# A change to a kernel

A Trainium2 kernel in raw Bass. Each change is traced through the code before it is run; then its result is given, and at the end why.

## The inputs

From the reference program:

~~~python
D_MODEL = 1024
BATCH = 1
SEQ = 256
DEPTH = 2
N_MEM = 256
HEAD_DIM = 64
EPS = 1e-6
MASK_VALUE = -1e9
LB_FLOOR = 1e-30
FOX_W = D_MODEL // 4
FOX_H = FOX_W // HEAD_DIM
FOX_BLOCK = 128
HG_W = D_MODEL // 4
HG_H = HG_W // HEAD_DIM
HG_K = HEAD_DIM
HG_V = HEAD_DIM
HG_CHUNK = 64
M2_W = D_MODEL // 2
M2_P = HEAD_DIM
M2_H = M2_W // M2_P
M2_G = 2
M2_N = 128
M2_CONV = 4
M2_CHUNK = 128
M2_CONV_CH = M2_W + 2 * M2_G * M2_N
D_MIX = FOX_W + HG_W + M2_W
IN_SPLITS = (FOX_W, FOX_W, FOX_W, FOX_H, HG_W, HG_W, HG_W, HG_W, M2_W, M2_CONV_CH, M2_H)
D_IN = 3 * FOX_W + FOX_H + 4 * HG_W + M2_W + M2_CONV_CH + M2_H
XA_H = 4
XA_D = D_MODEL // XA_H
D_FF = 128 * ((8 * D_MODEL // 3 + 127) // 128)
N_EXPERTS = 8
TOP_K = 2
MOE_BLOCK = 128
N_DENSE = (DEPTH + 1) // 2
N_MOE = DEPTH // 2
kernel_name = 'hybrid_fox_hgrn2_ssd_moe_trunk'
~~~

The reference program's inputs, by name, type and shape:

~~~text
x: float32 [1, 256, 1024]
mem: float32 [1, 256, 1024]
mix_norm_w: float32 [2, 1024]
w_in: float32 [2, 1024, 3340]
fox_f_bias: float32 [2, 4]
fox_norm_w: float32 [2, 256]
hg_lb_raw: float32 [2, 256]
hg_norm_w: float32 [2, 256]
m2_conv_w: float32 [2, 4, 1024]
m2_conv_b: float32 [2, 1024]
m2_dt_bias: float32 [2, 8]
m2_a_log: float32 [2, 8]
m2_d: float32 [2, 8]
m2_norm_w: float32 [2, 512]
w_out: float32 [2, 1024, 1024]
xa_norm_w: float32 [2, 1024]
xa_mem_norm_w: float32 [2, 1024]
xa_w_q: float32 [2, 1024, 1024]
xa_w_kv: float32 [2, 1024, 2048]
xa_w_o: float32 [2, 1024, 1024]
ffn_norm_w: float32 [2, 1024]
ffn_w1: float32 [1, 1024, 5632]
ffn_w2: float32 [1, 2816, 1024]
moe_router: float32 [1, 1024, 8]
moe_w1: float32 [1, 8, 1024, 5632]
moe_w2: float32 [1, 8, 2816, 1024]
final_norm_w: float32 [1024]
~~~

## The kernel

This version passes the check below. Parts that the changes do not touch are left out, as marked.

~~~python
from contextlib import ExitStack
import numpy as np
import concourse.bass as bass
from concourse import mybir
ALU = mybir.AluOpType
ACT = mybir.ActivationFunctionType
F32 = mybir.dt.float32
F32R = mybir.dt.float32r
U32 = mybir.dt.uint32
AX = mybir.AxisListType
P = 128
D = 1024
S = 256
NT = S // P
KT = D // P
# ... lines 16 to 18 left out
NE = 8
DH = 64
FOX_H, HG_H, M2_H = 4, 4, 8
EPS = 1e-6
# ... lines 23 to 29 left out
GATES = 256 + FOX_H + M2_H
RING = 4
XRING = 6
HRING = 3
# ... lines 34 to 38 left out
FFN_CHUNKS = W1_CHUNKS + W2_CHUNKS
PROJ = (("gate_small", "R"), ("hq_hf", "T"), ("fq_fk", "T"), ("fv_hi", "R"), ("xbc0", "T"), ("xbc1", "T"),
        ("z", "R"), ("xk0", "T"), ("xk1", "T"), ("xv0", "R"), ("out0", "R"), ("out1", "R"), ("xv1", "R"),
# ... lines 42 to 57 left out
for _name, _w in (("lb_raw", 4), ("router", KT * NE), ("final_w", D)):
    PCOL[_name] = (_n, _n + _w)
    _n += _w
NPAR = _n
# ... lines 62 to 68 stand in the diff
def constants():
# ... lines 70 to 79 stand in the diff
    masks = [r[:, None] == r[None, :]]
    for half in LEVELS:
        same = (r[:, None] // (2 * half)) == (r[None, :] // (2 * half))
        masks.append(same & ((r[:, None] // half) % 2 == 0) & ((r[None, :] // half) % 2 == 1))
    return np.stack(masks, axis=1).astype(np.uint32).reshape(P, -1)
def build(nc, x, mem, par, con, lvl, lin_w, ffn_w, out):
    groups = []
    for layer in range(DEPTH):
# ... lines 88 to 95 left out
    def chunk0(layer, name=None):
        base = layer * (LIN_CHUNKS + FFN_CHUNKS)
        return base + (LIN_CHUNKS if name is None else CIDX[name, 0])
    def last_chunk(layer, name):
        return layer * (LIN_CHUNKS + FFN_CHUNKS) + CIDX[name, 1]
    MOE0 = chunk0(1)
# ... lines 102 to 104 left out
    with ExitStack() as ctx:
        def sb(name, shape, dt=F32):
            return ctx.enter_context(nc.sbuf_tensor(name, shape, dt))[:]
        def sem(name):
            return ctx.enter_context(nc.semaphore(name))
# ... lines 110 to 126 left out
        kX = kvX[:, 0:2 * D].rearrange("p (k s) -> p k s", k=KT)
# ... lines 128 to 137 left out
        def carve(at, *shape):
            n = int(np.prod(shape))
            assert at + n <= ARENA, at + n
            v = arena[:, at:at + n]
            if len(shape) == 1:
                return v
            names = "abcd"[:len(shape)]
            return v.rearrange(f"p ({' '.join(names)}) -> p {' '.join(names)}",
                               **{c: s for c, s in zip(names[1:], shape[1:])})
        def const(name):
            return consts[:, CCOL[name][0]:CCOL[name][1]]
        def par_(name, layer=None):
# ... lines 150 to 171 left out
        Ql = carve(14368, 2, 2 * S)
        Kl = carve(15392, 2, 2 * S)
        ScT = carve(16416, FOX_H * NT, P)
        Mm = carve(8736, M2_H, 3 * P)
# ... lines 176 to 183 stand in the diff
        memrows = carve(8736, NT, D)
        qX = carve(0, KT, S)
        Px = carve(2048, 4 * NT, S)
        PTx = carve(11264, 4, 2, S)
        hTh, hTl = (over(name, at, NF * S).rearrange("p (f s) -> p f s", f=NF)
                    for name, at in (("hTh", 0), ("hTl", NF * S)))
# ... lines 190 to 194 left out
        xhTh, xhTl = (over(name, at, NF * P).rearrange("p (f s) -> p f s", f=NF)
                      for name, at in (("xhTh", 0), ("xhTl", NF * P)))
        xnh, xnl = (over(name, at, NT * D).rearrange("p (t d) -> p t d", t=NT)
                    for name, at in (("xnh", 2 * NF * P), ("xnl", 2 * NF * P + NT * D)))
# ... lines 199 to 208 left out
        X12, AX12, EX12, Z12, ZZ12, PO12, SP12, A12 = (
# ... lines 210 to 235 left out
        pb = ctx.enter_context(nc.psum_tensor("pb", [P, 8, 512], F32))[:]
# ... lines 237 to 255 left out
        ss_ready = sem("ss_ready")
# ... lines 257 to 286 left out
        hg_sel = sem("hg_sel")
        hg_wide = sem("hg_wide")
        hg_o = sem("hg_o")
        hg_ok = sem("hg_ok")
# ... lines 291 to 298 stand in the diff
        q_half = sem("q_half")
        xa_lg = sem("xa_lg")
        xa_max = sem("xa_max")
        xa_p = sem("xa_p")
# ... lines 303 to 345 left out
        def projected(eng, name, layer):
            eng.wait_ge(w_used, last_chunk(layer, name) + 1)
# ... lines 348 to 400 left out
        def _(pool):
            pool.wait_ge(first_in, 32)
            roots = [0]
            def root(cols):
                pool.wait_ge(ss_ready, roots[0] + 1)
                roots[0] += 1
                ss, rs = (v.rearrange("p (t c) -> p t c", c=10)[:, :, cols] for v in (ssq, rstd))
# ... lines 408 to 410 left out
            def root_rows():
                pool.wait_ge(ss_ready, roots[0] + 1)
# ... lines 413 to 415 left out
            def exponents(layer, lv):
# ... lines 417 to 437 left out
                nc.gpsimd.tensor_tensor(e[:, :, 1, 64:P], c[:, :, 1, 64:P],
                                        c[:, :, 1, 63:64].to_broadcast([P, 2, 64]), ALU.add).then_inc(pool_c, 1)
                pool.wait_ge(pool_c, layer + 1)
                nc.gpsimd.tensor_tensor(e[:, :, 0, 0:64], e[:, :, 0, 0:64], end, ALU.add).then_inc(hg_d, 1)
            def root_tile(t):
                pool.wait_ge(ss_ready, roots[0] + 1)
# ... lines 444 to 463 left out
        def _(act):
            split, squares = [0], [0]
            def split_to(n):
                while split[0] <= min(n, MOE0 - 1):
                    m = split[0]
                    act.wait_ge(slot_loaded[m % RING], 16 * (m // RING + 1))
                    if m >= HRING:
                        act.wait_ge(w_used, m - HRING + 1)
                    c = slice(0, width(m))
                    nc.scalar.activation(whi[:, m % HRING, c], raw[:, m % RING, c], ACT.Copy).then_inc(hi_ready, 1)
                    split[0] += 1
            def after(name, layer):
                split_to(last_chunk(layer, name) + HRING)
# ... lines 477 to 489 left out
            def normalise_tile(t, root):
                act.wait_ge(rs_ready, root)
                nc.scalar.activation(xn[:, t, :], h[:, t, :], ACT.Copy, scale=rstd[:, t:t + 1]).then_inc(xn_act, 1)
            def turn_out(no, dst, w, parts=range(4)):
                for b in parts:
                    act.wait_ge(turned, no + b + 1)
                    for i in range(2):
                        k = 2 * b + i
                        ins = nc.scalar.activation(dst[:, k, :], pb[:, turn_bank(no, b), i * S:(i + 1) * S], ACT.Copy,
                                                   scale=w[:, k:k + 1])
                    ins.then_inc(xT_hi, 1)
            def turn_out_tile(layer, what, w, t, parts=range(4)):
                for b in parts:
                    act.wait_ge(turned, turn_no(layer, what) + 4 * t + b + 1)
                    for i in range(2):
                        k = 2 * b + i
                        ins = nc.scalar.activation(xTh[:, k, t * P:(t + 1) * P],
                                                   pb[:, tile_bank(what, t, b), i * P:(i + 1) * P], ACT.Copy,
                                                   scale=w[:, k:k + 1])
                    ins.then_inc(xT_hi, 1)
            def take(name, layer, *ops):
                after(name, layer)
                projected(act, name, layer)
                b = bank(name, layer)
                for dst, a, z, func, scale, one in ops:
                    src = pb[:, b:b + 2, a:z] if one is None else pb[:, b + one, a:z]
                    ins = nc.scalar.activation(dst, src, func, scale=scale)
                ins.then_inc(lin_act, 1)
            def first_chunk(p, c):
                act.wait_ge(x_loaded[c], 16 * (1 + p * NE * FFN_CHUNKS // XRING))
                act.wait_ge(w_used, moe_chunk(p) + c - HRING + 1)
                nc.scalar.activation(whi[:, (MOE0 + c) % HRING, :], xraw_slots[c], ACT.Copy).then_inc(hi_ready, 1)
            def cols(ap):
                return ap.rearrange("p a s -> p (a s)")
            def tiles(ap):
                return ap.rearrange("p (b a) s -> p b (a s)", b=2)
            for layer in range(DEPTH):
                mix_w, gate0 = par_("mix_w", layer), chunk0(layer, PROJ[0][0])
                if layer == 0:
                    act.wait_ge(lbx_ready, 1)
                    nc.scalar.activation(lbe, lbe, ACT.Exp).then_inc(lbx_ready, 1)
# ... lines 531 to 536 left out
                else:
# ... lines 538 to 542 left out
                    act.wait_ge(w_used, chunk0(0) + FFN_CHUNKS)
# ... lines 544 to 549 left out
                if layer == 0:
                    act.wait_ge(tables_in, 32)
                    nc.scalar.activation(router_parts[:, :, 0, :], par_("router").rearrange("p (k e) -> p k e", e=NE),
                                         ACT.Copy).then_inc(router_split, 1)
# ... lines 554 to 557 left out
                for dst, odd, at in ((Qf, 0, 64), (Qf, 1, 0), (Kf, 0, 96), (Kf, 1, 32)):
                    rows = slice(at, at + 32)
                    unit = const("ident")[rows, at:at + 1].unsqueeze(2).to_broadcast([32, FOX_H // 2, S])
                    ins = nc.scalar.activation(dst[rows, odd:FOX_H:2, :], unit, ACT.Copy)
# ... lines 562 to 564 left out
                nc.scalar.activation(aexp, par_("a_log", layer), ACT.Exp)
                nc.scalar.activation(EX12, AX12, ACT.Exp, scale=-1.0).then_inc(e12_ready, 1)
                act.wait_ge(lin_act, evac_count(("hq_hf", layer)))
                nc.scalar.activation(hr, cols(hfT), ACT.Exp, scale=-1.0).then_inc(hg_e, 1)
                after("fq_fk", layer)
                projected(act, "fq_fk", layer)
                for one, dst, scale in ((0, Qf, DH ** -0.5), (1, Kf, 1.0)):
                    src = pb[:, bank("fq_fk", layer) + one, :].rearrange("p (a s) -> p a s", a=FOX_H // 2)
                    for odd in range(2):
                        r = slice(DH * odd, DH * odd + DH)
                        ins = nc.scalar.activation(dst[r, odd:FOX_H:2, :], src[r], ACT.Copy, scale=scale)
                ins.then_inc(lin_act, 1)
                turn_out(turn_no(layer, "mem"), memTh, par_("mem_w", layer))
                split_to(last_chunk(layer, "fv_hi") + 1)
                act.wait_ge(fox_c, layer + 1)
                sums = pb[:, 4, :].rearrange("p (a s) -> p a s", a=FOX_H // 2)
                for dst, odd, at in ((Kf, 1, 0), (Qf, 1, 32), (Kf, 0, 64), (Qf, 0, 96)):
                    rows = slice(at, at + 32)
                    ins = nc.scalar.activation(dst[rows, odd:FOX_H:2, :], sums[rows], ACT.Copy)
                ins.then_inc(fox_rows, 1)
                take("fv_hi", layer, (vtok, 0, 512, ACT.Copy, 1.0, None))
# ... lines 586 to 588 left out
                for hd in range(FOX_H):
                    for t in range(NT):
                        a, z = (0, P) if t == 0 else (P, 3 * P)
                        i = t * FOX_H + hd
# ... lines 593 to 598 stand in the diff
                    for b in range(2):
                        ins = nc.scalar.activation(
                            xraw[:, 4 * i + 2 * b:4 * i + 2 * b + 2, 3:],
                            pb[:, bank(f"xbc{i}", layer) + b, :].rearrange("p (a s) -> p a s", a=2), ACT.Copy)
                    ins.then_inc(lin_act, 1)
                def last_tap(i):
                    cw, cb = par_("conv_w", layer), par_("conv_b", layer)
                    act.wait_ge(lin_act, evac_count((f"xbc{i}", layer)))
                    for c in range(4 * i, 4 * i + 4):
                        ins = nc.scalar.activation(xcv[:, c, :], xraw[:, c, 3:3 + S], ACT.Identity,
                                                   scale=cw[:, 4 * c + 3:4 * c + 4], bias=cb[:, c:c + 1])
# ... lines 610 to 614 left out
                split_to(chunk0(layer, "xbc1") + HRING)
                def select_wide(lv):
# ... lines 617 to 621 left out
                    for k in range(0, P, 2 * half):
                        ins = nc.scalar.activation(ScT[k:k + half, :, k + half:k + 2 * half],
                                                   scores[k:k + half, :, k + half:k + 2 * half], ACT.Copy)
                    ins.then_inc(hg_wide, 1)
                for lv in range(1, NL):
                    act.wait_ge(hg_d, layer * (NL - 1) + lv)
                    act.wait_ge(hg_qk, layer * NL + max(1, lv - 1))
                    nc.scalar.activation(El[:, (lv - 1) % 2, :], Dl[:, (lv - 1) % 2, :], ACT.Exp).then_inc(hg_x, 1)
# ... lines 630 to 633 left out
                    if lv - 2 in WIDE:
                        select_wide(lv - 2)
                select_wide(NL - 2)
                split_to(chunk0(layer, "z") + HRING)
# ... lines 638 to 652 stand in the diff
                turn_out(turn_no(layer, "mixed"), xTh, par_("out_w", layer), range(2, 4))
                after("out0", layer)
                after("out1", layer)
                mean_square(h)
                split_to(chunk0(layer, "xv1") + HRING)
                turn_out(turn_no(layer, "xa"), xTh, par_("xa_w", layer))
                take("xv1", layer, (vX[:, :, 512:1024], 0, 512, ACT.Copy, 1.0, None))
                def queries(i, c):
                    act.wait_ge(w_used, last_chunk(layer, f"xq{i}") + c)
                    k = 4 * i + 2 * c
                    nc.scalar.activation(qX[:, k:k + 2, :].rearrange("p a s -> p (a s)"),
                                         pb[:, bank(f"xq{i}", layer) + c, :], ACT.Copy,
                                         scale=256 ** -0.5).then_inc(lin_act if c else q_half, 1)
                def softmax_exp(hd):
                    act.wait_ge(xa_max, 4 * layer + hd + 1)
                    for t in range(NT):
                        n = 2 * hd + t
                        ins = nc.scalar.activation(Px[:, n, :], pb[:, 4 + hd, t * S:(t + 1) * S], ACT.Exp,
                                                   bias=nmax[:, n:n + 1], accum_out=rsum[:, n:n + 1])
                    ins.then_inc(xa_p, 1)
                def weights_turned(hd):
                    act.wait_ge(xa_pt, 4 * layer + hd + 1)
                    nc.scalar.activation(PTx[:, hd, :, :].rearrange("p m s -> p (m s)"), pb[:, 4 + hd, :],
                                         ACT.Copy).then_inc(xa_pta, 1)
                def outputs_hi(i):
                    act.wait_ge(xa_o, 4 * layer + 2 * i + 2)
                    nc.scalar.activation(xTh[:, 4 * i:4 * i + 4, :].rearrange("p (b a) s -> p b (a s)", a=2),
                                         pb[:, 4 + 2 * i:6 + 2 * i, :], ACT.Copy).then_inc(xa_oh, 1)
                queries(0, 0)
                split_to(last_chunk(layer, "xq1") - 1)
                queries(0, 1)
                split_to(last_chunk(layer, "xq1") + 1)
# ... lines 685 to 697 left out
                if layer == DEPTH - 1:
                    nc.scalar.activation(rank_before, const("before"), ACT.Copy)
                    nc.scalar.activation(rank_ones, const("ones"), ACT.Copy).then_inc(rank_tables, 1)
# ... lines 701 to 707 left out
                if layer == 0:
                    for j in range(NF // 2):
                        split_to(chunk0(0) + 2 * j + 1 + HRING)
                        act.wait_ge(w_used, chunk0(0) + 2 * j + 2)
# ... lines 712 to 714 left out
                        nc.scalar.activation(hTh[:, 2 * j:2 * j + 2, :], gated[:, j % 2, :, :],
                                             ACT.Copy).then_inc(hT_hi, 1)
                    split_to(chunk0(0) + FFN_CHUNKS - 3 + HRING)
            for t in range(NT):
# ... lines 719 to 722 left out
                nc.scalar.activation(xnh[:, t, :], xn[:, t, :], ACT.Copy).then_inc(xn_hi, 1)
            act.wait_ge(rt_cols, 1)
            nc.scalar.activation(lgT[0:2 * NE, :], pb[0:2 * NE, 0, 0:S], ACT.Copy).then_inc(rt_copied, 1)
# ... lines 726 to 728 left out
            nc.scalar.activation(ge, gd, ACT.Exp).then_inc(rt_e, 1)
            def experts(p):
# ... lines 731 to 739 left out
                def outputs_hi(expert):
                    act.wait_ge(w_used, expert * FFN_CHUNKS + MOE0)
                    nc.scalar.activation(yh.rearrange("p (a c) -> p a c", a=2), pb[:, 2:4, :],
                                         ACT.Copy).then_inc(y_hi, 1)
                def selections_turned(pair):
                    act.wait_ge(selT_psum, pair + 1)
                    nc.scalar.activation(selT.rearrange("p e s -> p (e s)"), pb[:, 6, :],
                                         ACT.Copy).then_inc(selT_ready, 1)
                def two_experts(pair, last):
                    for e in range(2):
                        expert = pair * 2 + (e + p * NE)
                        done = [HRING]
                        def split_experts(m):
                            while done[0] <= m and not (last and e * FFN_CHUNKS + done[0] >= 2 * FFN_CHUNKS):
                                c = e * FFN_CHUNKS + done[0]
                                at = pair * (2 * FFN_CHUNKS) + (moe_chunk(p) + c)
                                act.wait_ge(x_loaded[c % XRING], pair * (2 * FFN_CHUNKS // XRING * 16) + 16 * (
                                    c // XRING + 1 + p * NE * FFN_CHUNKS // XRING))
                                act.wait_ge(w_used, at - HRING + 1)
                                nc.scalar.activation(whi[:, (MOE0 + c) % HRING, :], xraw_slots[c % XRING],
                                                     ACT.Copy).then_inc(hi_ready, 1)
# ... lines 761 to 786 left out
                nc.scalar.activation(yh[:, 0:512], pb[:, 2, :], ACT.Copy).then_inc(last_hi, 1)
                act.wait_ge(w_used, (p + 1) * NE * FFN_CHUNKS + MOE0)
                nc.scalar.activation(yh[:, 512:D], pb[:, 3, :], ACT.Copy).then_inc(last_hi, 1)
                return more if p == 0 else None
            def hidden_hi(eng, j, expert):
                eng.wait_ge(hid_turned, expert * (NF // 2) + (j + 1))
                nc.scalar.activation(xhTh[:, 2 * j:2 * j + 2, :],
                                     pb[:, 4 + j % 2, 0:2 * P].rearrange("p (f s) -> p f s", f=2),
                                     ACT.Copy).then_inc(hT_hi, 1)
# ... lines 796 to 802 left out
        def _(pe):
            ident = const("ident")
            upto, after, before, ones = const("upto"), const("after"), const("before"), const("ones")
            ones_after = consts[:, CCOL["ones"][0]:CCOL["ones"][0] + 2 * P]
            upto_ones = consts[:, CCOL["upto"][0]:CCOL["upto"][0] + 2 * P]
# ... lines 808 to 852 left out
            def project(name, layer, act_in, chunks=(0, 1), norm=None):
                g = GI[name, layer]
                prev = groups[g - 2]
                if 0 in chunks and g >= 2 and prev[0] != "w1":
                    pe.wait_ge(lin_dve if by_dve(prev) else lin_act, evac_count(prev))
                b = bank(name, layer)
                for c in chunks:
                    n = layer * (LIN_CHUNKS + FFN_CHUNKS) + CIDX[name, c]
                    pe.wait_ge(lo_ready, n + 1)
                    if PROJ[PIDX[name]][1] == "T":
                        w = [part.rearrange("p (k m) -> p k m", k=KT) for part in parts(n)]
                        for i in range(2):
                            for k in range(KT):
                                if norm and c == 0 and i == 0:
                                    columns_ready(layer, norm, k)
                                mm = split_product(pb[:, b + c, i * S:(i + 1) * S],
                                                   [part[:, k, i * P:(i + 1) * P] for part in w],
                                                   [part[:, k, :] for part in act_in], k == 0, k == KT - 1)
                    else:
                        w = [part.rearrange("p (k m) -> p k m", k=KT // 2) for part in parts(n)]
                        for t in range(NT):
                            for kk in range(KT // 2):
                                k = c * (KT // 2) + kk
                                if norm and t == 0:
                                    columns_ready(layer, norm, k)
                                mm = split_product(pb[:, b + t, 0:width(n) // (KT // 2)],
                                                   [part[:, k, t * P:(t + 1) * P] for part in act_in],
                                                   [part[:, kk, :] for part in w], k == 0, k == KT - 1)
                    mm.then_inc(w_used, 1)
            X, M = (xTh, xTl), (memTh, memTl)
            for layer in range(DEPTH):
# ... lines 884 to 886 left out
                else:
# ... lines 888 to 893 left out
                    rows_product("gate_small", layer, X, 0, 1, norm="mix")
                    rows_product("gate_small", layer, X, 1, 1, norm="mix")
                project("hq_hf", layer, X)
                project("fq_fk", layer, X)
                pe.wait_ge(tables_in, 32)
                turn(turn_no(layer, "mem"), rows_no(layer, "mem"))
                project("fv_hi", layer, X, (0,))
                pe.wait_ge(fox_w, layer + 1)
                pe.wait_ge(xT_lo, turn_no(layer, "mem") + 1)
                for a in range(FOX_H // 2):
                    o = pb[:, 4, a * S:(a + 1) * S]
                    nc.tensor.matmul(o[:, 0:P], Wf[:, 0, a, :], upto, start=True, stop=True)
                    nc.tensor.matmul(o[:, P:S], Wf[:, 0, a, :], ones, start=True, stop=False)
                    mm = nc.tensor.matmul(o[:, P:S], Wf[:, 1, a, :], upto, start=False, stop=True)
                mm.then_inc(fox_c, 1)
                project("fv_hi", layer, X, (1,))
# ... lines 910 to 913 left out
                for hd in range(FOX_H):
                    b = pb[:, 4 + hd, 0:3 * P]
                    nc.tensor.matmul(b[:, 0:P], Qf[:, hd, 0:P], Kf[:, hd, 0:P], start=True, stop=False)
                    nc.tensor.matmul(b[:, 0:P], ident, const("neg"), start=False, stop=True)
                    nc.tensor.matmul(b[:, P:3 * P], Qf[:, hd, P:S], Kf[:, hd, :], start=True, stop=False)
                    mm = nc.tensor.matmul(b[:, 2 * P:3 * P], ident, const("neg"), start=False, stop=True)
                mm.then_inc(fox_lg, 1)
                project("xbc0", layer, X, (0,))
                pe.wait_ge(fox_p, layer + 1)
                for hd in range(FOX_H):
                    for i in range(3):
                        n = 3 * hd + i
# ... lines 926 to 934 stand in the diff
                    o = pb[:, 7, :].rearrange("p (t h d) -> p t h d", t=NT, h=FOX_H)
                    nc.tensor.matmul(o[:, 0, hd, :], PTf[:, hd, 0, :], v[:, 0, :], start=True, stop=True)
                    nc.tensor.matmul(o[:, 1, hd, :], PTf[:, hd, 1, :], v[:, 0, :], start=True, stop=False)
                    mm = nc.tensor.matmul(o[:, 1, hd, :], PTf[:, hd, 2, :], v[:, 1, :], start=False, stop=True)
                mm.then_inc(fox_o, 1)
                project("xbc1", layer, X, (1,))
                pe.wait_ge(fox_ok, layer + 1)
                for lv in range(NL):
# ... lines 943 to 951 left out
                    for hd in range(HG_H):
                        r = slice(DH * (hd % 2), DH * (hd % 2) + DH)
# ... lines 954 to 965 left out
                    if lv in (1, 3):
                        project("z", layer, X, ((lv - 1) // 2,))
                project("xk0", layer, M, (0,))
                pe.wait_ge(hg_sel, (layer + 1) * (MASKED + 1))
                pe.wait_ge(hg_wide, (layer + 1) * len(WIDE))
                for hd in range(HG_H):
                    v = vtok[:, :, 256 + hd * DH:256 + (hd + 1) * DH]
                    at = 4 * (hd % 2) + 2 * (hd // 2)
                    o = pb[:, 7, :].rearrange("p (t h d) -> p t h d", t=NT, h=HG_H)
                    nc.tensor.matmul(o[:, 0, hd, :], ScT[:, at, :], v[:, 0, :], start=True, stop=True)
                    nc.tensor.matmul(o[:, 1, hd, :], ScO[:, at // 2, :], v[:, 0, :], start=True, stop=False)
# ... lines 977 to 984 stand in the diff
                    nc.tensor.matmul(pb[:, 4 + g, S:S + P], B[:, P:S], C[:, P:S], start=True, stop=True)
                for t in range(NT):
# ... lines 987 to 1007 stand in the diff
                    o = slice(hd * DH, (hd + 1) * DH)
                    nc.tensor.matmul(pb[:, 4, o], Mm[:, hd, 0:P], xh[:, 0, :], start=True, stop=True)
                    nc.tensor.matmul(pb[:, 5, o], Mm[:, hd, P:2 * P], xh[:, 0, :], start=True, stop=False)
# ... lines 1011 to 1017 stand in the diff
                project("out0", layer, X, (1,), norm="mixed")
                project("out1", layer, X, (1,))
                project("xv1", layer, M)
                turn(turn_no(layer, "xa"), rows_no(layer, "xa"))
                project("xq0", layer, X, norm="xa")
                project("xq1", layer, X, (0,))
                def attend(hd):
# ... lines 1025 to 1028 left out
                    for t in range(NT):
                        for k in range(2):
                            mm = nc.tensor.matmul(pb[:, 4 + hd, t * S:(t + 1) * S],
                                                  qX[:, 2 * hd + k, t * P:(t + 1) * P], kX[:, 2 * hd + k, :],
# ... lines 1033 to 1067 left out
                rows_product("xo1", layer, X, 1, 0).then_inc(tile0_done, 1)
# ... lines 1069 to 1264 left out
        def _(dve):
            chain, split = [0], [0]
            V = nc.vector
            def link(ins):
                chain[0] += 1
                ins.then_inc(dve_c, 1)
                dve.wait_ge(dve_c, chain[0])
            def split_to(n):
                while split[0] <= min(n, MOE0 - 1):
                    m = split[0]
                    dve.wait_ge(hi_ready, m + 1)
                    c = slice(0, width(m))
                    V.tensor_tensor(wlo[:, m % RING, c], raw[:, m % RING, c], whi[:, m % HRING, c].bitcast(F32),
                                    ALU.subtract).then_inc(lo_ready, 1)
                    split[0] += 1
            def after(name, layer):
                split_to(last_chunk(layer, name) + HRING)
# ... lines 1282 to 1285 left out
            def rstd_of(src):
# ... lines 1287 to 1290 left out
                V.tensor_scalar(ssq[:, 0:NT], ssq[:, 0:NT], EPS, None, ALU.add).then_inc(ss_ready, 1)
# ... lines 1292 to 1326 left out
            def bc(ap, n):
                return ap.unsqueeze(2).to_broadcast([P, ap.shape[1], n])
# ... lines 1329 to 1332 left out
            def add_rows(name, layer, half):
                projected(dve, name, layer)
                b = bank(name, layer)
                for t in (1, 0):
                    hh = h[:, t, half * 512:(half + 1) * 512]
                    V.tensor_tensor(hh, hh, pb[:, b + t, :], ALU.add).then_inc(lin_dve if t == 0 else (
# ... lines 1339 to 1351 left out
            for layer in range(DEPTH):
# ... lines 1353 to 1370 left out
                else:
# ... lines 1372 to 1374 left out
                    V.tensor_scalar(ssq[:, 1:2], ssq[:, 1:2], EPS, None, ALU.add).then_inc(ss_ready, 1)
# ... lines 1376 to 1426 left out
                link(V.scalar_tensor_tensor(out=PO12, in0=PO12, scalar=1.0, in1=Z12, op0=ALU.add, op1=ALU.mult))
                link(V.tensor_scalar(X12, X12, 0.0, None, ALU.max))
                link(V.scalar_tensor_tensor(out=SP12, in0=PO12, scalar=2.0, in1=X12, op0=ALU.mult, op1=ALU.add))
                for t in range(NT):
                    V.tensor_scalar(A12[:, t, 0:4], SP12[:, t, 0:4], -1.0, None, ALU.mult)
                    ins = V.scalar_tensor_tensor(out=A12[:, t, 4:12], in0=SP12[:, t, 4:12], scalar=-1.0, in1=aexp,
# ... lines 1433 to 1435 left out
                for odd in range(2):
                    V.tensor_copy(Wf[:, :, :, 64 - 64 * odd], SP12[:, :, odd:FOX_H:2])
                    ins = V.tensor_copy(Wf[:, :, :, 96 - 64 * odd], A12[:, :, odd:FOX_H:2])
                ins.then_inc(fox_w, 1)
                after("fq_fk", layer)
# ... lines 1441 to 1443 left out
                link(V.tensor_scalar(hr, he, 1.0, None, ALU.add))
                link(V.reciprocal(hr, hr))
                for a in range(2):
                    i = 2 * layer + a
                    c = slice(a * S, (a + 1) * S)
                    V.scalar_tensor_tensor(out=hk[:, c], in0=he[:, c], scalar=lb1m[:, i:i + 1], in1=hr[:, c],
                                           op0=ALU.mult, op1=ALU.mult)
                    ins = V.tensor_scalar(hl[:, c], hr[:, c], lb1m[:, i:i + 1], lbfl[:, i:i + 1], ALU.mult, ALU.add)
# ... lines 1452 to 1455 left out
                hq = hqT.rearrange("p a s -> p (a s)")
                V.tensor_scalar(hq, hq, DH ** -0.5, None, ALU.mult)
                V.memset(ScT, 0.0).then_inc(hg_qk, 1)
                split_to(last_chunk(layer, "fv_hi") + 2)
# ... lines 1460 to 1465 stand in the diff
                                            op0=ALU.mult, op1=ALU.add))
                V.tensor_tensor_scan(hc, const("restart"), hl, 0.0, ALU.mult, ALU.add).then_inc(hg_scan, 1)
                dve.wait_ge(fox_pt, layer + 1)
                V.tensor_copy(PTf.rearrange("p h i q -> p (h i q)"),
# ... lines 1470 to 1472 left out
                split_to(chunk0(layer, "xbc1") + HRING)
                dve.wait_ge(fox_o, layer + 1)
                V.tensor_tensor(xn[:, :, 0:256].rearrange("p t (h d) -> p t h d", d=DH),
                                pb[:, 7, :].rearrange("p (t h d) -> p t h d", t=NT, h=FOX_H),
                                rinv.rearrange("p (t h) -> p t h", t=NT).unsqueeze(3).to_broadcast([P, NT, FOX_H, DH]),
# ... lines 1478 to 1488 left out
                def select(lv):
# ... lines 1490 to 1497 left out
                    else:
                        if n:
                            dve.wait_ge(hg_sel, n)
                        V.copy_predicated(ScT, lmask[:, lv, :].unsqueeze(1).to_broadcast([P, 8, P]),
                                          pb[:, b:b + 2, :].rearrange("p b (i q) -> p (b i) q", q=P)
                                          ).then_inc(hg_sel, 1)
                for lv in range(1, NL):
                    operands(lv)
                    if lv == 3:
                        convolve(1)
                    if lv - 1 < MASKED:
# ... lines 1509 to 1529 stand in the diff
                    V.tensor_tensor(xcd[:, t, :].rearrange("p (h d) -> p h d", d=DH), tokens, bc(SP12[:, t, 4:12], DH),
# ... lines 1531 to 1553 stand in the diff
                link(V.tensor_tensor(om, om, zs, ALU.mult))
                link(V.tensor_tensor(sqh, om, om, ALU.mult))
                link(V.tensor_reduce(ss[:, :, 8:10], sqh.rearrange("p t (h d) -> p t h d", d=256), AX.X, ALU.add))
                V.tensor_scalar(ss[:, :, 8:10], ss[:, :, 8:10], 1.0 / 256, EPS, ALU.mult, ALU.add).then_inc(ss_ready, 1)
                turn_out(turn_no(layer, "mixed"), xTh, xTl, par_("out_w", layer), range(2))
                root()
                for t in range(NT):
                    a = xn[:, t, 512:1024].rearrange("p (h d) -> p h d", d=256)
                    ins = V.tensor_tensor(a, a, bc(rs[:, t, 8:10], 256), ALU.mult)
                ins.then_inc(xn_ready, 1)
                after("xk1", layer)
                after("xv0", layer)
                turn_out(turn_no(layer, "mixed"), xTh, xTl, par_("out_w", layer), range(2, 4))
                split_to(chunk0(layer, "out0") + HRING)
                add_rows("out0", layer, 0)
                after("out0", layer)
# ... lines 1570 to 1572 left out
                after("out1", layer)
                split_to(chunk0(layer, "xv1") + HRING)
                turn_out(turn_no(layer, "xa"), xTh, xTl, par_("xa_w", layer))
                after("xv1", layer)
                def softmax_max(hd):
                    dve.wait_ge(xa_lg, 4 * layer + hd + 1)
                    V.tensor_reduce(nmax[:, 2 * hd:2 * hd + 2],
                                    pb[:, 4 + hd, :].rearrange("p (t m) -> p t m", t=NT), AX.X,
                                    ALU.max, negate=True).then_inc(xa_max, 1)
                def softmax_scale(hd):
                    c = slice(2 * hd, 2 * hd + 2)
                    dve.wait_ge(xa_p, 4 * layer + hd + 1)
                    link(V.reciprocal(rinv[:, c], rsum[:, c]))
                    V.tensor_tensor(Px[:, c, :], Px[:, c, :], bc(rinv[:, c], S), ALU.mult).then_inc(xa_pn, 1)
# ... lines 1587 to 1628 left out
                V.tensor_scalar(ssq[:, 0:1], ssq[:, 0:1], EPS, None, ALU.add).then_inc(ss_ready, 1)
# ... lines 1630 to 1634 left out
                V.scalar_tensor_tensor(out=ssq[:, 1:2], in0=ssq[:, 2:3], scalar=EPS, in1=ssq[:, 3:4], op0=ALU.add,
                                       op1=ALU.add).then_inc(ss_ready, 1)
# ... lines 1637 to 1643 left out
                if layer == 0:
# ... lines 1645 to 1661 left out
                    V.tensor_scalar(ssq[:, 0:1], ssq[:, 0:1], EPS, None, ALU.add).then_inc(ss_ready, 1)
                    normalise_tile(0)
                    dve.wait_ge(w_used, chunk0(0) + FFN_CHUNKS)
# ... lines 1665 to 1681 left out
            V.tensor_tensor(routed_r, oh, lg, ALU.add).then_inc(rt_sum, 1)
# ... lines 1683 to 1692 left out
                        ins = V.tensor_scalar(sel[:, t, e, :], const("iota"), pos[:, p, t, bass.ds(pair * 2 + e, 1)],
                                              None, ALU.is_equal)
# ... lines 1695 to 1724 left out
            def experts(p):
# ... lines 1726 to 1789 left out
                for half in range(2):
# ... lines 1791 to 1794 left out
                    for t in range(NT):
                        dve.wait_ge(last_spread, 4 * p + 2 * half + t + 1)
                        V.scalar_tensor_tensor(out=h[:, t, c], in0=pb[:, 4 + 2 * half + t, :],
                                               scalar=gates[:, t, NE:NE + 1], in1=h[:, t, c],
                                               op0=ALU.mult, op1=ALU.add).then_inc(last_added, 1)
# ... lines 1800 to 1812 left out
def kernel(**inputs):
# ... lines 1814 to 1821 left out
    for l in range(DEPTH):
        heads = np.concatenate([a["fox_norm_w"][l], a["hg_norm_w"][l], a["m2_norm_w"][l]])
# ... lines 1824 to 1873 left out
~~~

## The check

Each version is built for the chip and then run in the instruction-level simulator with its race detector on. The run must end, and the outputs must be finite and agree with the reference within bounds. A version can fail by a data race, a semaphore race, a deadlock, NaN or inf, wrong values, a read of memory that it has not written, or a refusal by the build. The simulator fills memory that was never written with NaN and refuses most reads of bytes that still belong to an earlier tile. The race detector takes semaphore waits and drains, with what follows from them, as order. Queue order serves between TensorE's matmuls and transposes, except in the row-tile case below; on another engine it does not order a compute instruction's write after an earlier compute instruction's read, whatever the distance. It also counts as data races, when nothing orders them, two engines on one PSUM bank and 32-partition quadrant, reads included; two matmuls from different row tiles of one tiling mode into one bank and quadrant; and two Pool instructions in which different Q7 cores both read or both write the same 16 partitions, the cores being counted from each operand's start partition. A wait on an engine's compute instruction covers its earlier compute instructions. Most reads of SBUF or PSUM bytes last written under another tensor's name are refused, padding included.

## Change 1, to the kernel above

~~~diff
--- before.py
+++ after.py
@@ -62,7 +62,7 @@
 CCOL = {}
 _n = 0
 for _name, _w in (("ident", P), ("minus_half", 20), ("neg", P), ("upto", P), ("ones", P), ("after", P), ("m2mask", 3 * P),
-                  ("before", P), ("restart", 2 * S), ("iota", P), ("pair", NE)):
+                  ("before", P), ("restart", 2 * S), ("iota", P), ("pair", NE), ("units", 3)):
     CCOL[_name] = (_n, _n + _w)
     _n += _w
 NCONST = _n
@@ -70,10 +70,12 @@
     r = np.arange(P)
     upto = (r[:, None] <= r[None, :]).astype(np.float32)
     one = np.ones((P, P), np.float32)
+    even, odd = (np.arange(P)[:, None] % 32 == 0) * 1.0, (np.arange(P)[:, None] % 32 == 1) * 1.0
     restart = np.broadcast_to((np.arange(2 * S) % 64 != 0).astype(np.float32), (P, 2 * S))
     parts = [np.eye(P, dtype=np.float32), np.full((P, 20), -0.5), (upto - np.eye(P)) * NEG, upto, one, (r[:, None] > r[None, :]) * 1.0,
              upto, one, upto, upto - np.eye(P), restart, np.broadcast_to(np.arange(P), (P, P)),
-             (r[:, None] % NE == np.arange(NE)[None, :]) & (r[:, None] < 2 * NE)]
+             (r[:, None] % NE == np.arange(NE)[None, :]) & (r[:, None] < 2 * NE),
+             np.concatenate([even, odd, -odd], axis=1)]
     return np.concatenate([p.astype(np.float32) for p in parts], axis=1)
 def level_masks():
     r = np.arange(P)
@@ -176,8 +178,9 @@
         CBs = carve(11808, 2, 3 * P)
         xs = carve(12576, NT, 512)
         xcd = carve(4608, NT, 512)
-        ALm = carve(14368, NT, M2_H, P)
-        ABm = carve(2560, M2_H, P)
+        Wm = carve(9760, NT, 2, P)
+        Km = carve(2560, 2, S)
+        Qm = carve(3072, 2, S)
         ytmp = carve(3584, NT, 512)
         sq = carve(4608, NT, D)
         sqh = carve(5632, NT, 512)
@@ -291,8 +294,11 @@
         m2_t = sem("m2_t")
         m2_xs = sem("m2_xs")
         m2_cb = sem("m2_cb")
-        m2_a = sem("m2_a")
+        m2_w = sem("m2_w")
+        m2_c = sem("m2_c")
+        m2_rows = sem("m2_rows")
         m2_seg = sem("m2_seg")
+        m2_neg = sem("m2_neg")
         m2_e = sem("m2_e")
         m2_m = sem("m2_m")
         m2_y = sem("m2_y")
@@ -593,6 +599,11 @@
                         ins = nc.scalar.activation(Pf[:, hd, a:z], pb[:, 4 + hd, a:z], ACT.Exp,
                                                    bias=nmax[:, i:i + 1], accum_out=rsum[:, i:i + 1])
                 ins.then_inc(fox_p, 1)
+                act.wait_ge(m2_c, layer + 1)
+                even, odd, less = (const("units")[:, i:i + 1] for i in range(3))
+                sums = pb[:, 7, :].rearrange("p (r s) -> p r s", r=2)
+                nc.scalar.activation(Qm, sums, ACT.Identity, scale=even, bias=odd)
+                nc.scalar.activation(Km, sums, ACT.Identity, scale=less, bias=even).then_inc(m2_rows, 1)
                 def take_xbc(i):
                     after(f"xbc{i}", layer)
                     projected(act, f"xbc{i}", layer)
@@ -638,15 +649,15 @@
                 act.wait_ge(conv_ready, layer + 1)
                 nc.scalar.activation(xcv, xcv, ACT.Silu).then_inc(xcv_ready, 1)
                 take("z", layer, (zs, 0, 512, ACT.Silu, 1.0, None))
-                split_to(last_chunk(layer, "xk0") + 2)
+                def decays(r):
+                    act.wait_ge(m2_neg, 2 * layer + r + 1)
+                    nc.scalar.activation(Mm[:, 4 * r:4 * r + 4, :], pb[:, 4:8, 0:3 * P], ACT.Exp).then_inc(m2_e, 1)
+                decays(0)
+                take("xk0", layer, (tiles(kX[:, 0:4, :]), 0, 512, ACT.Copy, 1.0, None))
                 act.wait_ge(m2_t, layer + 1)
                 nc.scalar.activation(xs, pb[:, 6:8, :], ACT.Copy).then_inc(m2_xs, 1)
-                take("xk0", layer, (tiles(kX[:, 0:4, :]), 0, 512, ACT.Copy, 1.0, None))
-                for r in range(2):
-                    act.wait_ge(m2_seg, 2 * layer + r + 1)
-                    nc.scalar.activation(Mm[:, 4 * r:4 * r + 4, :], pb[:, 4:8, 0:3 * P], ACT.Exp).then_inc(m2_e, 1)
-                    if r == 1:
-                        split_to(chunk0(layer, "xk1") + HRING)
+                split_to(chunk0(layer, "xk1") + HRING)
+                decays(1)
                 take("xk1", layer, (tiles(kX[:, 4:8, :]), 0, 512, ACT.Copy, 1.0, None))
                 turn_out(turn_no(layer, "mixed"), xTh, par_("out_w", layer), range(2))
                 take("xv0", layer, (vX[:, :, 0:512], 0, 512, ACT.Copy, 1.0, None))
@@ -926,9 +937,16 @@
                         mm = nc.tensor.transpose(pb[:, 4 + n // 4, (n % 4) * P:(n % 4 + 1) * P],
                                                  Pf[:, hd, i * P:(i + 1) * P], ident)
                 mm.then_inc(fox_pt, 1)
+                pe.wait_ge(m2_w, layer + 1)
+                for rnd in range(2):
+                    o = pb[:, 7, rnd * S:(rnd + 1) * S]
+                    nc.tensor.matmul(o[:, 0:P], Wm[:, 0, rnd, :], const("after"), start=True, stop=True)
+                    mm = nc.tensor.matmul(o[:, P:S], Wm[:, 1, rnd, :], upto, start=True, stop=True)
+                mm.then_inc(m2_c, 1)
                 pe.wait_ge(lin_act, evac_count(("fv_hi", layer)))
                 project("xbc0", layer, X, (1,))
                 project("xbc1", layer, X, (0,))
+                pe.wait_ge(m2_rows, layer + 1)
                 pe.wait_ge(fox_ptc, layer + 1)
                 for hd in range(FOX_H):
                     v = vtok[:, :, hd * DH:(hd + 1) * DH]
@@ -977,8 +995,20 @@
                     mm = nc.tensor.matmul(o[:, 1, hd, :], ScT[:, at + 1, :], v[:, 1, :], start=False, stop=True)
                 mm.then_inc(hg_o, 1)
                 project("xk0", layer, M, (1,))
+                def segments(rnd):
+                    for i in range(4):
+                        r = slice(32 * i, 32 * i + 32)
+                        nc.tensor.matmul(pb[:, 4 + i, 0:2 * P], Km[r, rnd, 0:P], Qm[r, rnd, :], start=True, stop=True)
+                    for i in range(4):
+                        r = slice(32 * i, 32 * i + 32)
+                        mm = nc.tensor.matmul(pb[:, 4 + i, 2 * P:3 * P], Km[r, rnd, P:S], Qm[r, rnd, P:S], start=True,
+                                              stop=True)
+                    mm.then_inc(m2_seg, 1)
+                pe.wait_ge(hg_ok, layer + 1)
+                segments(0)
+                project("xk1", layer, M, (0,))
                 pe.wait_ge(xcv_ready, layer + 1)
-                pe.wait_ge(hg_ok, layer + 1)
+                pe.wait_ge(m2_e, 2 * layer + 1)
                 for g in range(2):
                     B, C = xcv[:, 4 + g, :], xcv[:, 6 + g, :]
                     nc.tensor.matmul(pb[:, 4 + g, 0:S], B[:, 0:P], C, start=True, stop=True)
@@ -987,21 +1017,11 @@
                     for c in range(4):
                         mm = nc.tensor.transpose(pb[:, 6 + t, c * P:(c + 1) * P], xcv[:, c, t * P:(t + 1) * P], ident)
                 mm.then_inc(m2_t, 1)
-                pe.wait_ge(m2_a, layer + 1)
+                project("xk1", layer, M, (1,))
                 pe.wait_ge(m2_cb, layer + 1)
                 pe.wait_ge(m2_xs, layer + 1)
-                for rnd in range(2):
-                    if rnd:
-                        project("xk1", layer, M, (0,))
-                        pe.wait_ge(m2_e, 2 * layer + 1)
-                    for i in range(4):
-                        hd = 4 * rnd + i
-                        b = pb[:, 4 + i, :]
-                        nc.tensor.matmul(b[:, 0:2 * P], ALm[:, 0, hd, :], upto_ones, start=True, stop=False)
-                        nc.tensor.matmul(b[:, P:2 * P], ABm[:, hd, :], upto, start=False, stop=True)
-                        mm = nc.tensor.matmul(b[:, 2 * P:3 * P], ALm[:, 1, hd, :], upto, start=True, stop=True)
-                    mm.then_inc(m2_seg, 1)
-                project("xk1", layer, M, (1,))
+                segments(1)
+                project("xv0", layer, M, (0,))
                 pe.wait_ge(m2_m, 2 * layer + 2)
                 for hd in range(M2_H):
                     xh = xcd[:, :, hd * DH:(hd + 1) * DH]
@@ -1011,7 +1031,7 @@
                     mm = nc.tensor.matmul(pb[:, 5, o], Mm[:, hd, 2 * P:3 * P], xh[:, 1, :], start=False, stop=True)
                 mm.then_inc(m2_y, 1)
                 turn(turn_no(layer, "mixed"), rows_no(layer, "heads"), range(2))
-                project("xv0", layer, M)
+                project("xv0", layer, M, (1,))
                 project("out0", layer, X, (0,), norm="mixed")
                 turn(turn_no(layer, "mixed"), rows_no(layer, "m2"), range(2, 4))
                 project("out1", layer, X, (0,))
@@ -1460,6 +1480,11 @@
                 dve.wait_ge(fox_lg, layer + 1)
                 V.tensor_reduce(nmax[:, 0:4], pb[:, 4:8, 0:P], AX.X, ALU.max, negate=True)
                 V.tensor_reduce(nmax[:, 4:8], pb[:, 4:8, P:3 * P], AX.X, ALU.max, negate=True).then_inc(fox_max, 1)
+                for t in range(NT):
+                    at = Wm[:, t, :, :].rearrange("p r (i x) -> p r i x", x=32)[:, :, :, 0:2]
+                    log = A12[:, t, 4:12].rearrange("p (r i) -> p r i", r=2).unsqueeze(3).to_broadcast([P, 2, 4, 2])
+                    ins = V.tensor_scalar(at, log, 2.0 * t - 1.0, None, ALU.mult)
+                ins.then_inc(m2_w, 1)
                 after("fv_hi", layer)
                 dve.wait_ge(hg_l, layer + 1)
                 link(V.scalar_tensor_tensor(out=hl, in0=hc, scalar=-60.0 * float(np.log(2.0)) / 2.0 ** 60, in1=hl,
@@ -1509,21 +1534,25 @@
                         select(lv - 1)
                 select(NL - 1)
                 split_to(chunk0(layer, "z") + HRING)
-                V.tensor_copy(ABm, bc(A12[:, 1, 4:12], P))
-                for t in range(NT):
-                    ins = V.tensor_tensor(ALm[:, t, :, :], const("after").unsqueeze(1).to_broadcast([P, M2_H, P]),
-                                          bc(A12[:, t, 4:12], P), ALU.mult)
-                ins.then_inc(m2_a, 1)
                 dve.wait_ge(hg_o, layer + 1)
                 V.tensor_copy(xn[:, :, 256:512], pb[:, 7, :].rearrange("p (t c) -> p t c", t=NT)).then_inc(hg_ok, 1)
                 ss = ssq.rearrange("p (t c) -> p t c", c=10)
                 rs = rstd.rearrange("p (t c) -> p t c", c=10)
                 heads = xn[:, :, 0:512]
+                def nonpositive(rnd):
+                    dve.wait_ge(m2_seg, 2 * layer + rnd + 1)
+                    own = pb[:, 4:8, 0:3 * P].rearrange("p b (i s) -> p b i s", i=3)[:, :, 0:3:2, :]
+                    V.tensor_scalar(own, own, 0.0, None, ALU.min).then_inc(m2_neg, 1)
                 after("z", layer)
+                dve.wait_ge(hg_ok, layer + 1)
+                link(V.tensor_tensor(sqh, heads, heads, ALU.mult))
+                link(V.tensor_reduce(ss[:, :, 0:8], sqh.rearrange("p t (h d) -> p t h d", d=DH), AX.X, ALU.add))
+                V.tensor_scalar(ss[:, :, 0:8], ss[:, :, 0:8], 1.0 / DH, EPS, ALU.mult, ALU.add).then_inc(ss_ready, 1)
+                nonpositive(0)
+                after("xk0", layer)
                 dve.wait_ge(m2_t, layer + 1)
                 V.tensor_tensor(CBs, pb[:, 4:6, 0:3 * P], const("m2mask").unsqueeze(1).to_broadcast([P, 2, 3 * P]),
                                 ALU.mult).then_inc(m2_cb, 1)
-                after("xk0", layer)
                 dve.wait_ge(m2_xs, layer + 1)
                 for t in range(NT):
                     tokens = xs[:, t, :].rearrange("p (h d) -> p h d", d=DH)
@@ -1531,23 +1560,22 @@
                                     ALU.mult)
                     V.tensor_tensor(ytmp[:, t, :].rearrange("p (h d) -> p h d", d=DH), tokens,
                                     bc(par_("m2_d", layer), DH), ALU.mult)
-                dve.wait_ge(hg_ok, layer + 1)
-                link(V.tensor_tensor(sqh, heads, heads, ALU.mult))
-                link(V.tensor_reduce(ss[:, :, 0:8], sqh.rearrange("p t (h d) -> p t h d", d=DH), AX.X, ALU.add))
-                V.tensor_scalar(ss[:, :, 0:8], ss[:, :, 0:8], 1.0 / DH, EPS, ALU.mult, ALU.add).then_inc(ss_ready, 1)
-                dve.wait_ge(m2_cb, layer + 1)
-                for rnd in range(2):
+                def decayed(rnd):
                     dve.wait_ge(m2_e, 2 * layer + rnd + 1)
                     m = Mm[:, 4 * rnd:4 * rnd + 4, :]
                     V.tensor_tensor(m, m, CBs[:, rnd, :].unsqueeze(1).to_broadcast([P, 4, 3 * P]),
                                     ALU.mult).then_inc(m2_m, 1)
-                split_to(chunk0(layer, "xk1") + HRING)
+                dve.wait_ge(m2_cb, layer + 1)
+                decayed(0)
                 root()
                 for t in range(NT):
                     a = xn[:, t, 0:512].rearrange("p (h d) -> p h d", d=DH)
                     ins = V.tensor_tensor(a, a, bc(rs[:, t, 0:8], DH), ALU.mult)
                 link(ins)
                 V.tensor_tensor(xn[:, :, 256:512], xn[:, :, 256:512], gate, ALU.mult).then_inc(xn_ready, 1)
+                split_to(chunk0(layer, "xk1") + HRING)
+                nonpositive(1)
+                decayed(1)
                 dve.wait_ge(m2_y, layer + 1)
                 om = xn[:, :, 512:1024]
                 link(V.tensor_tensor(om, ytmp, pb[:, 4:6, :], ALU.add))
~~~

### Trace

1. The diff in order.
 - `CCOL` and `constants()` gain `units`, 3 columns: even, odd, -odd.
 - `ALm` and `ABm` go. `Wm` is at arena 9760..10272, `Km` at 2560..3072, `Qm` at 3072..3584.
 - Semaphore `m2_a` goes. `m2_w`, `m2_c`, `m2_rows`, `m2_neg` arrive.
 - ScalarE writes `Qm`, `Km` from bank 7 after `fox_p`, then runs `decays(0)`, xk0, xs, `decays(1)`, xk1.
 - PE puts sums in bank 7 after `fox_pt`, and `segments(0/1)` with 32-row operands in banks 4..7. xv0 is split around the y products.
 - DVE fills `Wm` and clamps PSUM in `nonpositive`. The head mean square moves earlier, and `decayed(0)`, `decayed(1)` are apart.

2. Constants. The parts end `restart`, `iota`, `pair`, then a (P,3) block, in the order of the names. Even is 1 at rows 0, 32, 64, 96, and odd at rows 1, 33, 65, 97. ScalarE has passed `act.wait_ge(tables_in, 32)` in layer 0 and PE waits for the same before turning mem. The growth is 12 bytes per partition.

3. Algebra. `Wm[:, t, r, 32i+{0,1}]` gets A12 of head 4r+i times 2t-1: -A for t=0, +A for t=1. The view is [P,2,4,2] on both sides. The product with `after` (k>s) gives c(s) = -(sum of A beyond s) in tile 0; with `upto` it gives the running sum in tile 1. `Qm` row 32i is c, row 32i+1 is 1; `Km` row 32i is 1, row 32i+1 is -c. The product is c(q)-c(k), the sum of A over (k, q]. For k=5, q=9: -suf(9)+suf(5) = A6..A9. Columns 0:256 take keys of tile 0 with all queries, and 256:384 tile 1 with tile 1, which is the old layout. Signs and heads agree.

4. Do the other 30 rows of each group carry garbage? They are multiplied by scale 0 and given bias 0, so only NaN or inf would survive. The unwritten `Wm` columns lie inside `memrows`, 8736..10784, which was filled earlier, so they are written, and likely finite, under the one arena tensor. In layer 1 the same region is first filled with rows of `memrows` again. Zero results.

5. Positive exponents above the diagonal. `own` picks blocks 0 and 2 by `0:3:2`, and `min 0` makes their exp 1, which the `m2mask` in `CBs` removes. Block 1 has c(q)≤0 and -c(k)≤0, so it needs no clamp. The write is fp32 to PSUM with one tensor input, which the Trainium skill's PSUM page allows VectorE.

6. Bank 7 in the fox phase. It held head 3's logits, read by DVE before `fox_max` and by ScalarE before `fox_p`. PE waits for `fox_p` before its transposes (12 of them, banks 4..6) and the new sums. ScalarE waits for `m2_c`, and PE waits for `m2_rows` before the fox output reuses bank 7. Each start begins a group on its own columns; no group is left open when another starts. Closed.

7. Overwrites in SBUF. `Wm` is written after DVE's `fox_lg` wait, which covers the mem turn on PE. `Qm`/`Km` are written after `m2_c`, which covers PE's reads of `Pf`, `Qf` and `Kf`. What else is carved at 2560..3584 or 9760..10272 between those points and `segments(1)` is in left-out lines 150 to 171; that cannot be decided here. `Qm` ends where `ytmp` (3584) begins, and `sqh` is 5632..6656. Printed regions do not clash in that interval.

8. Row tiles. In `segments`, row tile i writes only bank 4+i, in both loops, so different row tiles never share a bank. Is the switch from full-array writes ordered? Round 0 follows `hg_ok`, `hg_sel` and `hg_wide`. The next full products in 4..7 wait for `m2_e` ≥ 2·layer+1, and round 1 waits for `m2_cb` and `m2_xs`. The y products wait for `m2_m` 2·layer+2, which needs `m2_e` round 1. No conflict.

9. Clamp against exp. DVE waits `m2_seg`, increments `m2_neg`, ScalarE waits `m2_neg` and reads banks 4..7. Round 0 values in layer 0 are 1,1,1, round 1 values 2,2,2, and layer 1 uses 3 and 4. `Mm` heads 0..3 (8736..10272) overwrite `Wm` only after `m2_seg`, later than `m2_c` on PE.

10. Fox phase deadlock. DVE's `Wm` fill follows its own `fox_max`, with no new wait, so `m2_w` arrives. PE reaches `m2_c` without needing later chunks, ScalarE then goes on to `take_xbc`. No cycle.

11. Weight ring. Let xk0 be chunks a, a+1; xk1 a+2, a+3; xv0 a+4, a+5. ScalarE's z take splits to a+2 and DVE's `after("z")` to a+2, so PE can do xk1's first chunk. `nonpositive(0)` needs only `segments(0)`, `decays(0)` follows, xk0's take splits to a+4 (needs a+1 used). DVE's `after("xk0")` gives lo a+3 and a+4. PE passes `m2_e`, gives `m2_t`, uses a+3. ScalarE copies xs, and its split to a+5 needs a+2 used. DVE's split to a+5 stands before `nonpositive(1)` and is met by that. PE runs `segments(1)`, then xv0 chunk 0 (a+4) after xk0's evacuation, already made. Then `m2_m` arrives; a+5 is ready for xv0 chunk 1. Out0's a+6 is split in xk1's take. No cycle.

12. DVE order. The moved mean square waits `hg_ok`; `hg_o` already covers ScalarE's `hg_wide` work. `ss_ready` and `root()` keep their sequence. `xcd` is covered by the `m2_m` wait, `ytmp` by `link(ins)` after `root()`. xv0's open accumulation stays in its projection banks while y uses 4 and 5.

13. Weighing. Nothing printed fails. The riskiest new access is `Qm`/`Km` living from the fox phase on; `act.wait_ge(m2_c, layer + 1)` closes the start, and the hidden carves leave a remainder of doubt. The forecast is a pass.

Verdict before the run: it passes the check (chance of passing: 80 in 100).

### Result

The version passed the check. It also gave the right result on a Trainium2 chip.

## Why change 1 passed

A near version produced NaN or inf:

~~~text
NonfiniteError: dt.float32@pb_set+2048:[[4096, 128], [512, 4], [1, 384]]_acted has 1296 nonfinite elements, 0.6591796875%
~~~

From that version to this one:

~~~diff
--- before.py
+++ after.py
@@ -299,4 +299,5 @@
         m2_rows = sem("m2_rows")
         m2_seg = sem("m2_seg")
+        m2_neg = sem("m2_neg")
         m2_e = sem("m2_e")
         m2_m = sem("m2_m")
@@ -650,5 +651,5 @@
                 take("z", layer, (zs, 0, 512, ACT.Silu, 1.0, None))
                 def decays(r):
-                    act.wait_ge(m2_seg, 2 * layer + r + 1)
+                    act.wait_ge(m2_neg, 2 * layer + r + 1)
                     nc.scalar.activation(Mm[:, 4 * r:4 * r + 4, :], pb[:, 4:8, 0:3 * P], ACT.Exp).then_inc(m2_e, 1)
                 decays(0)
@@ -1539,4 +1540,8 @@
                 rs = rstd.rearrange("p (t c) -> p t c", c=10)
                 heads = xn[:, :, 0:512]
+                def nonpositive(rnd):
+                    dve.wait_ge(m2_seg, 2 * layer + rnd + 1)
+                    own = pb[:, 4:8, 0:3 * P].rearrange("p b (i s) -> p b i s", i=3)[:, :, 0:3:2, :]
+                    V.tensor_scalar(own, own, 0.0, None, ALU.min).then_inc(m2_neg, 1)
                 after("z", layer)
                 dve.wait_ge(hg_ok, layer + 1)
@@ -1544,4 +1549,5 @@
                 link(V.tensor_reduce(ss[:, :, 0:8], sqh.rearrange("p t (h d) -> p t h d", d=DH), AX.X, ALU.add))
                 V.tensor_scalar(ss[:, :, 0:8], ss[:, :, 0:8], 1.0 / DH, EPS, ALU.mult, ALU.add).then_inc(ss_ready, 1)
+                nonpositive(0)
                 after("xk0", layer)
                 dve.wait_ge(m2_t, layer + 1)
@@ -1558,7 +1564,6 @@
                     dve.wait_ge(m2_e, 2 * layer + rnd + 1)
                     m = Mm[:, 4 * rnd:4 * rnd + 4, :]
-                    V.scalar_tensor_tensor(out=m, in0=m, scalar=1.0,
-                                           in1=CBs[:, rnd, :].unsqueeze(1).to_broadcast([P, 4, 3 * P]),
-                                           op0=ALU.min, op1=ALU.mult).then_inc(m2_m, 1)
+                    V.tensor_tensor(m, m, CBs[:, rnd, :].unsqueeze(1).to_broadcast([P, 4, 3 * P]),
+                                    ALU.mult).then_inc(m2_m, 1)
                 dve.wait_ge(m2_cb, layer + 1)
                 decayed(0)
@@ -1570,4 +1575,5 @@
                 V.tensor_tensor(xn[:, :, 256:512], xn[:, :, 256:512], gate, ALU.mult).then_inc(xn_ready, 1)
                 split_to(chunk0(layer, "xk1") + HRING)
+                nonpositive(1)
                 decayed(1)
                 dve.wait_ge(m2_y, layer + 1)
~~~

The riskiest point is the exponent. The removed code multiplied A by the `after` mask before summing, so every segment was a sum of nonpositive A. The new rows form c(q)-c(k) from `Qm` and `Km`. For a key after its query in the same tile this is minus a sum of A, hence positive. `nonpositive` clamps blocks 0 and 2 with `V.tensor_scalar(own, own, 0.0, None, ALU.min)`. ScalarE's `act.wait_ge(m2_neg, 2 * layer + r + 1)` puts the Exp after that clamp. `m2mask` then zeroes those entries, and block 1 is already nonpositive.

In the near version ScalarE waited only for `m2_seg`, and `op0=ALU.min` came after the Exp. The message names the activation's result for the `pb` operand at offset 2048 = 4 x 512, that is bank 4, with shape 128 x 4 x 384. That is the read of `pb[:, 4:8, 0:3 * P]`. 1296 of 196608 elements is 0.6591796875%. They are overflows where the key, which is the partition, comes after the query: the version that passed clamps only blocks 0 and 2 before the Exp. The message gives neither the round nor the layer. The later minimum could not help, because the simulator stops at the Exp's own nonfinite output. That deciding rule comes from the message.

Row tiles are safe too: row tile i writes only bank 4+i.

The trace in hindsight. The forecast was right. Step 5 decided it, with step 9 for the order: positive exponents sit where the key comes after the query, the clamp makes their exp 1, and `m2_neg` stands before the Exp. Step 5 did not say that the unclamped Exp overflows, which the near run shows. Step 5's "above the diagonal" is false for the stored tile: partitions are keys and columns are queries, and `upto` keeps key <= query, so the discarded positive entries lie below the diagonal. Its conclusion does not change. Step 7 left the carves in the omitted lines open, and the pass settles that doubt for the check. Step 4 on the unwritten `Wm` columns being finite and step 12 on the projection banks also rested on left-out lines; both held in the run, which ended finite and correct.

To carry over. When masked sums before an Exp are replaced by a difference of running sums, check the sign of the entries that a later mask discards, and that any clamp acts before the Exp and is waited for by it.
